# A change to a kernel

A Trainium2 kernel in raw Bass. Each change is traced through the code before it is run; then its result is given, and at the end why.

## The inputs

From the reference program:

~~~python
D_MODEL = 1024
BATCH = 1
SEQ = 256
DEPTH = 1
N_MEM = 256
ATTN_HEADS = 8
ATTN_HEAD_DIM = D_MODEL // 16
DILATED_PATTERNS = ((128, 1), (512, 4), (2048, 16))
RET_HEADS = 4
RET_QK_DIM = D_MODEL // 16
RET_V_DIM = D_MODEL // 8
RET_CHUNK = 128
RET_BASE_EXP = 5
ATTN_WIDTH = ATTN_HEADS * ATTN_HEAD_DIM
RET_QK_WIDTH = RET_HEADS * RET_QK_DIM
RET_V_WIDTH = RET_HEADS * RET_V_DIM
MIX_WIDTH = ATTN_WIDTH + RET_V_WIDTH
IN_PROJ_COLS = 3 * ATTN_WIDTH + 2 * RET_QK_WIDTH + 2 * RET_V_WIDTH
MEM_HEADS = 4
MEM_HEAD_DIM = D_MODEL // MEM_HEADS
N_GROUPS = 4
EXPERTS_PER_GROUP = 8
N_EXPERTS = N_GROUPS * EXPERTS_PER_GROUP
EXPERT_TOP_K = 2
EXPERT_FF = D_MODEL // 2
MOE_BLOCK = 128
NORM_EPS = 1e-6
GN_EPS = 1e-5
NEG_INF = -1e30
DEPTH_2 = 2
HEAD_DIM = 64
BLK = 128
GRID_W = 64
WIN_HEADS = 4
WIN_KV_HEADS = 2
WINDOW = 128
MLA_HEADS = 4
MLA_Q_RANK = 256
MLA_KV_RANK = 128
MLA_NOPE = 64
MLA_ROPE = 32
MLA_V = 64
AX_HEADS = 4
AX_KV_HEADS = 2
DIFF_HEADS = 4
DIFF_QK = 32
def setup_inputs(seed=0):
    out = dict(first_inputs(seed))
    for name, value in second_inputs(seed + 1).items():
        if name != "x":
            out[name + "_2"] = value
    return out
def setup_inputs(seed=0):
    import zlib
    import numpy as np
    out = dict(_drawn_inputs(seed))
    spreads = {}
    factors = {'attn_q_norm_w': 2.729,
     'mem_q_norm_w': 3.449,
     'mem_k_norm_w': 3.367,
     'win_sink_2': 8.0,
     'mla_q_norm_2': 8.0,
     'mla_kv_norm_2': 8.0,
     'ax_q_norm_2': 8.0,
     'ax_k_norm_2': 8.0,
     'diff_subln_2': 8.0}
    for name, (base, spread) in spreads.items():
        noise = np.random.default_rng([zlib.crc32(name.encode()), seed]).standard_normal(out[name].shape)
        drawn = base * np.exp(spread * noise) if base else spread * noise
        out[name] = jnp.asarray(drawn.astype(out[name].dtype))
    for name, factor in factors.items():
        out[name] = (out[name] * factor).astype(out[name].dtype)
    return out
~~~

## The kernel

This version passes the check below. Parts that the changes do not touch are left out, as marked.

~~~python
from contextlib import ExitStack
import numpy as np
import concourse.bass as bass
from concourse import mybir
F32 = mybir.dt.float32
F32R = mybir.dt.float32r
I32 = mybir.dt.int32
ALU = mybir.AluOpType
ACT = mybir.ActivationFunctionType
X = mybir.AxisListType.X
P = 128
S = 256
NT = S // P
D = 1024
KD = D // P
CH = 2048
# ... lines 17 to 20 left out
MH, MD = 4, 256
PROJ1 = 3 * AH * AD + 2 * RH * 64 + 2 * RH * RV
NE, EG, NG = 32, 8, 4
FE = 512
CAP = 32
TEAM = P // CAP
TEAMS = NE // TEAM
# ... lines 28 to 30 left out
DFF = 2816
FT = DFF // P
FTW = 3 * D
# ... lines 34 to 41 left out
N_CONST = 9
LROW = 384 + 4 + 128 + 2
DENSE1, DENSE2 = 32, 14
# ... lines 45 to 48 left out
def bc(ap, n):
    return ap.unsqueeze(len(ap.shape)).to_broadcast(list(ap.shape) + [n])
class Steps:
    def __init__(self, eng, sem):
        self.eng, self.sem, self.n, self.base = eng, sem, 0, 0
    def then(self, ins):
        ins.then_inc(self.sem, 1)
        self.n += 1
        return ins
    def sync(self):
        self.eng.wait_ge(self.sem, self.base + self.n)
    def link(self, ins):
        self.then(ins)
        self.sync()
# ... lines 63 to 65 left out
def build(nc, d_x, d_mem, d_w1, d_we, d_wf, d_w2, d_cT1, d_row1, d_wr, d_cT2, d_row2, d_ln, d_tab, d_bias, d_out):
    ctx = ExitStack()
    with ctx:
# ... lines 69 to 82 left out
        ident = sb("ident", [P, P])
        before = sb("before", [P, P])
# ... lines 85 to 103 left out
        xTh = at("xTh", xT_at, [P, KD, S], F32R)
# ... lines 105 to 107 left out
        proj = at("proj", work, [P, NT, PROJ1])
        xn = at("xn", work, [P, NT, D])
        mq = at("mq", work + 8192, [P, NT, D])
# ... lines 111 to 113 left out
        mv = at("mv", work + 45056, [P, NT, D])
        cat = at("cat", work + 53248, [P, NT, D])
        memt = at("memt", work + 53248, [P, NT, D])
        mk = at("mk", work + 53248, [P, NT, D])
        tmp = at("tmp", work + 61440, [P, D])
# ... lines 119 to 132 left out
        wh = [at(f"wh{i}", work + i * 4 * FTW, [P, FTW], F32R) for i in range(2)]
        wl = [at(f"wl{i}", work + (2 + i) * 4 * FTW, [P, FTW], F32R) for i in range(2)]
        xh = at("xh", work + 16 * FTW, [P, KD, S], F32R)
        xl = at("xl", work + 16 * FTW + 8192, [P, KD, S], F32R)
# ... lines 137 to 141 left out
        proj2 = at("proj2", work, [P, NT, PROJ2])
# ... lines 143 to 151 left out
        bank = [ctx.enter_context(nc.psum_tensor(f"bank{i}", [P, 512], F32)) for i in range(8)]
        def sem(name):
            return ctx.enter_context(nc.semaphore(name))
        first_in = sem("first_in")
        consts_in = sem("consts_in")
# ... lines 157 to 168 left out
        d_used = sem("d_used")
# ... lines 170 to 172 left out
        sumsq = sem("sumsq")
        var_ok = sem("var_ok")
        pow_ok = sem("pow_ok")
        pool_step = sem("pool_step")
        xn_ok = sem("xn_ok")
        t_src = sem("t_src")
        t_ps = sem("t_ps")
        t_out = sem("t_out")
        den_a = sem("den_a")
# ... lines 182 to 210 left out
        m_yA = sem("m_yA")
        m_yV = sem("m_yV")
# ... lines 213 to 218 stand in the diff
        wl_ok = sem("wl_ok")
        f_gu = sem("f_gu")
        f_sg = sem("f_sg")
        f_h = sem("f_h")
        f_dn = sem("f_dn")
# ... lines 224 to 235 left out
        ss, rs = small[:, 0:2], small[:, 4:6]
        ssq = small[:, 8:40].rearrange("p (t h) -> p t h", t=NT)
        rsq = small[:, 40:72].rearrange("p (t h) -> p t h", t=NT)
# ... lines 239 to 249 left out
        def tok(i):
            return slice(i * P, (i + 1) * P)
# ... lines 252 to 286 left out
        for h in range(4):
# ... lines 288 to 291 left out
            units2.append(Unit([q], [k], [proj2[:, t, c:c + 64] for t in range(NT)], 64 ** -0.5,
                               cat2[:, :, 512 + h * 64:512 + (h + 1) * 64]))
        for h in range(BH):
            q, _ = head_rows(qkT2, 10 + h, 0, BQ)
            _, k = head_rows(qkT2, 14 + h, 0, BQ)
            units2.append(Unit([q], [k], [vm[:, t, h, :] for t in range(NT)], BQ ** -0.5,
# ... lines 298 to 304 stand in the diff
            return range(v * FTW // CH, ((v + 1) * FTW - 1) // CH + 1)
        last_tile = {v % FSLOTS: v for v in range(FT)}
        D_AT = 9
        e_slot = [(DENSE1 + j) % SLOTS1 for j in range(SLOTS1)] + list(range(SLOTS1, SLOTS))
        dense_slot = [(D_AT + c) % SLOTS for c in range(DENSE2)]
        last_dense = {s: c for c, s in enumerate(dense_slot)}
        class Run:
            def __init__(self, slots, lands, parts, highs, used, high, low_v, low_p, t, th):
                self.slots, self.lands, self.parts, self.highs = slots, lands, parts, highs
                self.used, self.high, self.low_v, self.low_p, self.t, self.th = used, high, low_v, low_p, t, th
            def width(self, c):
# ... lines 316 to 318 left out
        def run1(r):
            first = [0, 8, 20, 24, 28]
# ... lines 321 to 325 left out
        runs1 = [run1(r) for r in range(5)]
        def run2(l, r):
            chunks = [range(0, PART2[3]), range(PART2[4], DENSE2)][r]
            land = [dense_ready(l, c) for c in chunks]
            done = l * (DENSE2 - 1) + DENSE1 + r * PART2[3]
            low_v = l * (DENSE2 - 5) + (DENSE1 - 10 + r * (PART2[3] - 2))
            return Run([s for s, _ in land], [v for _, v in land], [[(4, D), (8, D), (9, W3)], [(4, D)]][r], high2,
                       l * DENSE2 + (DENSE1 + chunks[0]), done, low_v, l * 4 + (10 + 2 * r),
                       l * T2 + (T1 + [4, 19][r]), l * 8 + (20 + 4 * r))
        def act_high(act, run, c):
# ... lines 336 to 341 stand in the diff
            eng.wait_ge(dh_ok, run.high + (c + 1))
            n, s = run.width(c), run.slots[c]
            eng.tensor_tensor(slot_r[s][:, 0:n], slot[s][:, 0:n], run.highs[c % 2][:, 0:n].bitcast(F32),
                              ALU.subtract).then_inc(dlp_ok if c < 2 else dlv_ok, 1)
        def act_high_T(act, run, weights=None):
            for j in range(4):
                act.wait_ge(t_ps, run.t + (j + 1))
                if weights is None:
                    ins = act.activation(xTh[:, 2 * j:2 * j + 2].rearrange("p k s -> p (k s)"), bank[4 + j][:], ACT.Copy)
                else:
                    for b in range(2):
                        k = 2 * j + b
                        ins = act.activation(xTh[:, k], bank[4 + j][:, b * S:(b + 1) * S], ACT.Copy,
                                             scale=weights[:, k:k + 1])
                ins.then_inc(th_ok, 1)
        def dve_low_T(dve, run, dst, weights=None):
# ... lines 358 to 375 left out
        def inverse_root(pool, dst):
            half = minus_half[:, 0:1]
            for _ in range(len(dst.shape) - 2):
                half = half.unsqueeze(1)
            pool.tensor_tensor(dst, dst, half.to_broadcast(list(dst.shape)), ALU.pow).then_inc(pow_ok, 1)
        LAST = {}
        for n_c, (e, c) in enumerate(TEAM_CHUNKS):
            LAST[e, "u" if c < 4 else "d"] = n_c + 1
        def load_turns(eng):
# ... lines 385 to 392 stand in the diff
                    ins = pe.matmul(bank[0][:, i * 64:i * 64 + NG + NE], xT[:, k, tok(i)], wr[:, k],
                                    start=(k == 0), stop=(k == KD - 1))
# ... lines 395 to 401 left out
            last = load_turns(pe)
# ... lines 403 to 467 left out
        def act_moe(act, st):
            act.wait_ge(r_ok, 1)
            act.activation(gs[:, 0:10], gs[:, 0:10], ACT.Exp).then_inc(r_ex, 1)
            last = load_turns(act)
# ... lines 472 to 495 left out
        def dve_moe(dve, st):
            dve_T(dve, xT, KD, 34, colw[:, 8])
            el, em, key = route[:, 0], route[:, 1], route[:, 2]
            first, second = route[:, 3], route[:, 4]
# ... lines 500 to 546 left out
            last = load_turns(dve)
# ... lines 548 to 586 left out
            ins.then_inc(x_ok, 1)
# ... lines 588 to 597 left out
        def layer_loads(sp):
            for p in range(2):
                sp.sem_inc(f_land[p], 16)
            with sp.Fori(0, LAYERS) as l:
                for f in range(2):
                    g = l * 2 + f
                    def tile(v, p):
                        sp.wait_ge(f_land[p], (g * (FT // 2) + v // 2 + 1) * 16)
                        sp.dma_start(ring[:, bass.ds(ring_tile(v), FTW)], d_wf[g * FT + v]).then_inc(f_land[p], 16)
                    for v in range(FSLOTS):
                        if f == 0:
                            sp.wait_ge(wl_ok, g * FFN_W + (2 * last_tile[v] + 2))
                        else:
                            sp.wait_ge(d_used, l * DENSE2 + (DENSE1 + 1 + max(last_dense[s] for s in chunks_in(v))))
                        tile(v, v % 2)
                    with sp.Fori(FSLOTS // 2, FT // 2) as i:
                        for p in range(2):
                            sp.wait_ge(wl_ok, g * FFN_W + i * 4 + (2 * p + FFN_W + 2 - 2 * FSLOTS))
                            sp.wait_ge(f_land[p], (g * (FT // 2) + i + 1) * 16)
                            sp.dma_start(ring[:, bass.ds(ring_tile(i * 2 + p), FTW)],
                                         d_wf[g * FT + i * 2 + p]).then_inc(f_land[p], 16)
                    if f == 0:
                        for c in range(DENSE2):
                            s = dense_slot[c]
                            if c < SLOTS:
                                sp.wait_ge(wl_ok, g * FFN_W + (FFN_W + 2 * max(last_tile[q] for q in tiles_in(s)) + 2))
# ... lines 624 to 640 stand in the diff
            if f == 0:
# ... lines 642 to 648 stand in the diff
            pe.wait_ge(t_out, tb + 4)
            def up(t, p):
                pe.wait_ge(wl_ok, g * FFN_W + t * 2 + (FFN_W + 1))
                for m in range(2):
                    for k in range(KD):
                        cols = slice(k * 2 * P + m * P, k * 2 * P + (m + 1) * P)
                        for n, (w, v) in enumerate(((wh, xh), (wh, xl), (wl, xh))):
# ... lines 656 to 662 stand in the diff
                    for v, w in ((hh, wh), (hl, wh), (hh, wl)):
                        for c in range(2):
# ... lines 665 to 670 stand in the diff
                for p in range(2):
                    up(i * 2 + (p + 1), 1 - p)
# ... lines 673 to 679 stand in the diff
            for j in range(4):
                act.wait_ge(t_ps, tb + (j + 1))
                act.activation(xh[:, 2 * j:2 * j + 2].rearrange("p k s -> p (k s)"), bank[4 + j][:], ACT.Copy)\
# ... lines 683 to 685 left out
            def high(t, p, down):
                cols = slice(2 * D, FTW) if down else slice(0, 2 * D)
                n = cols.stop - cols.start
                act.activation(wh[p][:, cols], ring[:, bass.ds(ring_tile(t) + cols.start, n)], ACT.Copy).then_inc(wh_ok, 1)
            def landed(t, half, p):
                act.wait_ge(f_land[p], (g * (FT // 2) + half + 2) * 16)
            def silu(t, p):
                act.wait_ge(f_gu, g * FT + t + 1)
                act.activation(sg[:, p], bank[4 + p][:, 0:S], ACT.Silu).then_inc(f_sg, 1)
            def down_free(t):
                act.wait_ge(f_dn, g * (FT + 1) + t + 1)
# ... lines 697 to 712 left out
        def dve_ffn(dve, st, l, f):
            g = l * 2 + f
            tb = l * T2 + (T1 + (0 if f == 0 else T2 - 4))
            for j in range(4):
                dve.wait_ge(t_ps, tb + (j + 1))
# ... lines 718 to 721 left out
            def low(t, half, p, down):
                cols = slice(2 * D, FTW) if down else slice(0, 2 * D)
                n = cols.stop - cols.start
                dve.wait_ge(wh_ok, g * FFN_W + t * 2 + (2 if down else 1))
                dve.tensor_tensor(wl[p][:, cols], ring[:, bass.ds(ring_tile(t) + cols.start, n)],
                                  wh[p][:, cols].bitcast(F32), ALU.subtract).then_inc(wl_ok, 1)
            def hidden(t, p):
                dve.wait_ge(f_sg, g * FT + t + 1)
                dve.tensor_tensor(hf[:, p], sg[:, p], bank[4 + p][:, S:2 * S], ALU.mult).then_inc(f_hv, 1)
                dve.wait_ge(f_hv, (g * FT + t) * 2 + 1)
                dve.tensor_copy(hh[p][:], hf[:, p]).then_inc(f_hv, 1)
                dve.wait_ge(f_hv, (g * FT + t) * 2 + 2)
# ... lines 734 to 737 left out
            st.then(dve.tensor_scalar(x[:], x[:], ALPHA, None, ALU.mult))
            with dve.Fori(0, FT // 2 - 1) as i:
                for p in range(2):
                    hidden(i * 2 + p, p)
                    low(i * 2 + (p + 1), 0, 1 - p, True)
                    low(i * 2 + (p + 2), 0, p, False)
# ... lines 744 to 761 stand in the diff
            st.then(dve.tensor_copy(nrd[:, 0, 0:1], bn[:, 0, 0, 0:1]))
            for i in range(NT):
                st.then(dve.bn_aggr(mean[:, i], bn[:, i].rearrange("p c k -> p (c k)")))
            st.sync()
            dve.tensor_scalar(rs, mean[:, :, 1], 1.0, EPS2, ALU.mult, ALU.add).then_inc(var_ok, 1)
            dve.wait_ge(ln_in, (l * 3 + n + 1) * 16)
            for i in range(NT):
                st.then(dve.scalar_tensor_tensor(x[:, i], x[:, i], mean[:, i, 0:1], ln[:, 0], ALU.subtract, ALU.mult))
            st.sync()
            dve.wait_ge(pow_ok, l * POW2 + (POW1 + [1, 4, 5][n]))
            for i in range(NT):
                ins = dve.scalar_tensor_tensor(x[:, i], x[:, i], rs[:, i:i + 1], ln[:, 1], ALU.mult, ALU.add)
                if i < NT - 1:
                    ins.then_inc(x0_ok, 1)
            ins.then_inc(x_ok, 1)
        CQ = B0
        def pe_layers(pe, tokens):
            with pe.Fori(0, LAYERS) as l:
# ... lines 780 to 786 stand in the diff
                        pe.wait_ge(den_a, l * 3 + 7)
                        pe.wait_ge(den_v, l * 3 + 7)
                    pe_part(pe, run2(l, 0), n, xTl2, n)
                pe.wait_ge(den_a, l * 3 + 8)
                pe.wait_ge(t_src, l * 2 + 5)
                pe_T(pe, [[proj2[:, i, CQ + b * P:CQ + (b + 1) * P] for i in range(NT)] for b in range(3)], tb + 4)
                pe.wait_ge(t_out, tb + 6)
                s, value = dense_ready(l, PART2[3])
                pe.wait_ge(d_land[s], value)
                pe.wait_ge(den_a, l * 3 + 9)
# ... lines 797 to 802 left out
                ins.then_inc(d_used, 1)
# ... lines 804 to 806 left out
                pe.wait_ge(t_out, tb + 11)
                def between(u):
                    if 1 <= u < 5:
# ... lines 810 to 812 left out
                        if j >= 2:
                            pe.wait_ge(t_out, tb + (10 + j))
# ... lines 815 to 818 left out
                        ins.then_inc(t_ps, 1)
                    if u == 13:
                        pe.wait_ge(t_out, tb + 15)
# ... lines 822 to 825 left out
                pe.wait_ge(t_src, l * 2 + 6)
                pe_T(pe, tokens(cat2), tb + 15)
                pe.wait_ge(t_out, tb + 19)
                pe_part(pe, run2(l, 1), 0, xTl2, 0)
                pe_ffn(pe, l, 1, tokens)
        def act_layers(act, st):
            with act.Fori(0, LAYERS) as l:
                act.wait_ge(x_ok, l * 3 + 3)
# ... lines 834 to 837 left out
                act.wait_ge(x_ok, l * 3 + 4)
                act.dma_start(bias[:].rearrange("p h t s -> p (h t s)"), d_bias[1]).then_inc(bias_in, 16)
                tb = l * T2 + (T1 + 4)
                used = l * DENSE2 + DENSE1
                run = run2(l, 0)
                act.wait_ge(f_dn, (l * 2 + 1) * (FT + 1))
                act_high(act, run, 0)
# ... lines 845 to 852 stand in the diff
                act.wait_ge(d_used, used + PART2[4])
                for i in range(NT):
                    ins = act.activation(qm[:, i].rearrange("p h d -> p (h d)"), bank[i][:, 0:BH * BQ], ACT.Copy)
                ins.then_inc(c_a, 1)
                run = run2(l, 1)
                def between(u):
                    if u == 6:
                        act.wait_ge(t_ps, tb + 15)
# ... lines 861 to 864 left out
                act.wait_ge(t_src, l * 2 + 6)
# ... lines 866 to 870 left out
        def dve_layers(dve, st):
            before_layers = st.n
            with dve.Fori(0, LAYERS) as l:
                st.base, st.n = l * DVE_PAD + before_layers, 0
                dve_ffn(dve, st, l, 0)
                tb = l * T2 + (T1 + 4)
                used = l * DENSE2 + DENSE1
# ... lines 878 to 884 left out
                dve.tensor_reduce(lam2, prod, X, ALU.add).then_inc(lam_in, 1)
                def squares():
                    dve.wait_ge(den_a, l * 3 + 7)
# ... lines 888 to 933 left out
                dve.wait_ge(d_used, used + PART2[4])
# ... lines 935 to 943 left out
                def between(u):
                    if 1 <= u < 5:
                        j = u - 1
                        dve.wait_ge(t_ps, tb + (12 + j))
                        dve.tensor_copy(qkT2[0:BQ, 10 + 2 * j:12 + 2 * j, :],
                                        bank[6 + j % 2][0:BQ].rearrange("p (b s) -> p b s", b=2)).then_inc(t_out, 1)
                    if u == 13:
# ... lines 951 to 954 left out
                        dve.tensor_scalar(rsq[:, :, 0:4], ssq[:, :, 0:4], 1.0 / 64, EPS2, ALU.mult, ALU.add).then_inc(var_ok, 1)
                    if u == 15:
                        dve.wait_ge(pow_ok, l * POW2 + (POW1 + 3))
                        st.link(dve.tensor_scalar(rsq[:, :, 0:4], rsq[:, :, 0:4], row2[:, 517:518], None, ALU.mult))
                        for i in range(NT):
                            od = cat2[:, i, 768:1024].rearrange("p (h d) -> p h d", h=4)
                            ins = dve.tensor_tensor(od, od, bc(rsq[:, i, 0:4], 64), ALU.mult)
                            if i < NT - 1:
                                st.link(ins)
                        ins.then_inc(t_src, 1)
                dve_units(dve, st, units2, lg2, l * UNITS2 + UNITS1, old=1, between=between)
                run = run2(l, 1)
# ... lines 967 to 974 stand in the diff
        def pool_layers(pool, st):
            before_layers = st.n
            def rotate(x1, x2, cos, sin, y1, y2, t):
                st.then(pool.tensor_tensor(t[0], x1, cos, ALU.mult))
                st.then(pool.tensor_tensor(t[1], x2, sin, ALU.mult))
                st.then(pool.tensor_tensor(t[2], x1, sin, ALU.mult))
# ... lines 981 to 989 left out
            with pool.Fori(0, LAYERS) as l:
                st.base, st.n = l * POOL_PAD + before_layers, 0
                pool.wait_ge(var_ok, l * VAR2 + (VAR1 + 1))
# ... lines 993 to 995 left out
                pool.wait_ge(var_ok, l * VAR2 + (VAR1 + 2))
# ... lines 997 to 1031 left out
        def _(sp):
# ... lines 1033 to 1039 left out
            for t in (before, ones, iota, rel, desc, rope):
                n = int(np.prod(t.shape[1:]))
                dst = t[:] if len(t.shape) == 2 else t[:].rearrange(
# ... lines 1043 to 1053 left out
            if STOP <= 2:
                sp.wait_ge(x_ok, STOP)
# ... lines 1056 to 1058 left out
            def expert_chunk(turn, j):
                e, c = TEAM_CHUNKS[j]
                src = d_we[((turn % TEAMS) * TEAM + e) * 6 + c]
                s = e_slot[j % SLOTS]
                sp.dma_start(slot[s], src).then_inc(e_land[s], 16)
            for j in range(SLOTS):
                sp.wait_ge(d_used, min(DENSE1 - SLOTS1 + j + 1, DENSE1))
                expert_chunk(0, j)
            last = load_turns(sp)
# ... lines 1068 to 1074 left out
            for j in range(SLOTS, 2 * SLOTS):
                sp.wait_ge(e_used, last * 24 + (j - SLOTS + 1))
                expert_chunk(last, j)
            if STOP <= 3:
                sp.wait_ge(x_ok, STOP)
# ... lines 1080 to 1082 left out
            sp.wait_ge(e_used, last * 24 + 24)
            layer_loads(sp)
            sp.wait_ge(x_ok, 3 + 3 * LAYERS)
            sp.dma_start(d_out.rearrange("(t p) d -> p t d", p=P), x[:]).then_inc(out_done, 16)
            sp.wait_ge(out_done, 16)
        def pe_T(pe, srcs, base, rows=P, credit=0):
            for j in range(0, len(srcs), 2):
                n = j // 2
                if n >= 4:
                    pe.wait_ge(t_out, base + (n - 3))
                for b, src in enumerate(srcs[j:j + 2]):
# ... lines 1094 to 1102 stand in the diff
                if c < 2:
                    pe.wait_ge(dlp_ok, run.low_p + (c + 1))
                else:
                    pe.wait_ge(dlv_ok, run.low_v + (c - 1))
# ... lines 1107 to 1124 stand in the diff
                ins = act.activation(dst[:, c0:c1], bank[sel + c0 // 512][:, 0:c1 - c0], ACT.Copy)
            ins.then_inc(den_a, 1)
        def evac_dve(dve, n, base_used, dst, width=D):
            dve.wait_ge(d_used, base_used)
            sel = 4 * (n % 2) + 2
            for c0 in range(0, width, 512):
                c1 = min(c0 + 512, width)
                ins = dve.tensor_copy(dst[:, c0:c1], bank[sel + c0 // 512][:, 0:c1 - c0])
            ins.then_inc(den_v, 1)
        def dve_T(dve, dst, nblocks, base, weights=None, rows=P):
            for j in range(0, nblocks, 2):
                b = min(2, nblocks - j)
                dve.wait_ge(t_ps, base + (j // 2 + 1))
                src = bank[4 + (j // 2) % 4][0:rows, 0:b * S].rearrange("p (b s) -> p b s", b=b)
# ... lines 1139 to 1186 left out
        def act_units(act, units, lg, n0, old=0, between=None):
            for u, unit in enumerate(units):
# ... lines 1189 to 1194 left out
                for i in range(NT):
                    if unit.bias is None:
                        src, dst, scale = bank[b][:, i * S:(i + 1) * S], lg[:, b, i, 0:S], unit.scale
                    else:
                        w = S + (unit.sink is not None)
                        src = dst = lg[:, b, i, 0:w]
                        scale = 1.0
                    ins = act.activation(dst, src, ACT.Exp, bias=nmax[:, b, i:i + 1], scale=scale,
                                         accum_out=den[:, b, i:i + 1])
# ... lines 1204 to 1210 left out
        def dve_logits(dve, st, u, n, unit, lg, old):
# ... lines 1212 to 1216 left out
            src = bank[b][:].rearrange("p (i s) -> p i s", i=NT)
# ... lines 1218 to 1227 left out
        def dve_output(dve, st, u, n, unit):
# ... lines 1229 to 1231 left out
            src = bank[4 + b][:, 0:NT * unit.dv].rearrange("p (i d) -> p i d", i=NT)
# ... lines 1233 to 1244 left out
        def dve_units(dve, st, units, lg, n0, old=0, between=None):
# ... lines 1246 to 1274 left out
        POW_NORM = [1, 2, 9, 11]
# ... lines 1276 to 1280 left out
        def _(pool):
            st = Steps(pool, pool_step)
            st.link(pool.memset(minus_half[:], -0.5))
            def rows(k):
                pool.wait_ge(sumsq, k + 1)
                power(pool, st, rs, ss, 1.0 / D, EPS1)
            def heads(k, n, width):
                pool.wait_ge(var_ok, k)
# ... lines 1289 to 1295 left out
            heads(1, MH, MD)
# ... lines 1297 to 1299 left out
            for h in range(RH):
                pool.wait_ge(var_ok, 3 + h)
# ... lines 1302 to 1307 stand in the diff
                return
            rows(3)
# ... lines 1310 to 1313 left out
        def _(pe):
            pe.wait_ge(first_in, 32)
            pe.wait_ge(z_ok, 1)
            def tokens(t):
                return [[t[:, i, b * P:(b + 1) * P] for i in range(NT)] for b in range(KD)]
            pe.wait_ge(xn_ok, 1)
# ... lines 1320 to 1323 left out
            pe.wait_ge(den_a, 2)
            pe.wait_ge(den_v, 2)
            pe.wait_ge(xn_ok, 2)
            pe_T(pe, tokens(xn), 4)
            pe.wait_ge(t_src, 1)
            pe.wait_ge(t_out, 8)
            pe_T(pe, tokens(mk), 8)
            for n in (2, 3, 4):
                if n == 3:
                    pe.wait_ge(t_out, 12)
                if n == 4:
                    pe.wait_ge(den_a, 3)
                    pe.wait_ge(den_v, 3)
                pe_part(pe, runs1[1], n - 2, xTl1, n)
            pe.wait_ge(den_a, 5)
            pe.wait_ge(t_src, 2)
# ... lines 1340 to 1343 left out
            def between(u):
                if u < 2 * RH:
                    if u % 2 == 1:
                        pe_ret_values(pe, u // 2)
                    elif u > 0:
                        pe_ret_scores(pe, u // 2)
            pe.wait_ge(consts_in, 16 * N_CONST)
            pe_units(pe, units1[:AH], lg1, 0, between=between)
            pe.wait_ge(t_src, 3)
            pe_T(pe, tokens(cat), 18)
            pe.wait_ge(t_out, 22)
# ... lines 1355 to 1367 stand in the diff
            pe.wait_ge(o_ok, UNITS1)
            pe_T(pe, tokens(cat), 30)
# ... lines 1370 to 1373 left out
            pe_moe(pe, tokens)
# ... lines 1375 to 1378 left out
        def _(act):
            st = Steps(act, act_step)
            def norm(k, src, dst):
                for i in range(NT):
                    ins = act.activation(tmp[:], src[:, i], ACT.Square, accum_out=ss[:, i:i + 1])
                    if i < NT - 1:
                        st.link(ins)
                ins.then_inc(sumsq, 1)
                act.wait_ge(pow_ok, POW_NORM[k])
# ... lines 1388 to 1393 stand in the diff
            for c in range(2):
                act_high(act, runs1[0], c)
            act_high_T(act, runs1[0], colw[:, 0])
            for c in range(2, 4):
                act_high(act, runs1[0], c)
# ... lines 1399 to 1410 stand in the diff
            act.wait_ge(lgam, 3)
            act.activation(lt[:, 3], lt[:, 2], ACT.Ln).then_inc(lgam, 1)
            act.wait_ge(den_v, 5)
            act.wait_ge(den_a, 5)
            act.activation(proj[:, :, 2560:3072], proj[:, :, 2560:3072], ACT.Silu).then_inc(gate_ok, 1)
# ... lines 1416 to 1423 left out
                act_high(act, runs1[2], c)
            act_units(act, units1[:AH], lg1, 0, between=between)
# ... lines 1426 to 1442 stand in the diff
            act_high_T(act, runs1[4])
            for c in range(2, 4):
# ... lines 1445 to 1452 stand in the diff
            act_layers(act, st)
        @block.vector
        def _(dve):
            st = Steps(dve, dve_step)
            dve.sem_inc(wl_ok, 2 * FT)
            dve.memset(zeros[:], 0.0).then_inc(z_ok, 1)
            def head_squares(src, heads, width):
                for i in range(NT):
                    t = tmp[:, 0:heads * width].rearrange("p (h w) -> p h w", h=heads)
                    st.link(dve.tensor_tensor(t, src[i], src[i], ALU.mult))
                    ins = dve.tensor_reduce(ssq[:, i, 0:heads], t, X, ALU.add)
                    if i < NT - 1:
                        st.link(ins)
                ins.then_inc(var_ok, 1)
            def head_scale(k, src, heads, width, post):
                dve.wait_ge(pow_ok, k)
                for i in range(NT):
                    ins = dve.tensor_tensor(src[i], src[i], bc(rsq[:, i, 0:heads], width), ALU.mult)
# ... lines 1471 to 1486 stand in the diff
                low(dve, runs1[0], c)
            evac_dve(dve, 0, PART1[1], mk[:, 1])
            low(dve, runs1[0], 5)
            dve.wait_ge(den_a, 1)
            dve.wait_ge(den_v, 1)
            mk_heads = [mk[:, i].rearrange("p (h w) -> p h w", h=MH) for i in range(NT)]
            head_squares(mk_heads, MH, MD)
# ... lines 1494 to 1499 left out
            dve.wait_ge(consts_in, 16 * N_CONST)
# ... lines 1501 to 1505 left out
            def project(c):
                low(dve, runs1[1], c)
                if c == 5:
                    dve.wait_ge(den_a, 3)
# ... lines 1510 to 1518 left out
            dve.tensor_scalar(lt[:, 2], lt[:, 1], 1.0, None, ALU.add).then_inc(lgam, 1)
# ... lines 1520 to 1523 left out
            def exponents(h):
# ... lines 1525 to 1527 left out
                dve.scalar_tensor_tensor(dec[:, h % 2], rel[:, 1], lgm[:, RH + h:RH + h + 1], dec[:, h % 2],
                                         ALU.mult, ALU.add).then_inc(rd_in, 1)
# ... lines 1530 to 1534 left out
            def ret_out(h):
# ... lines 1536 to 1543 left out
                ins.then_inc(var_ok, 1)
                dve.wait_ge(pow_ok, 5 + h)
# ... lines 1546 to 1562 left out
            dve.wait_ge(ro_ok, RH)
            dve.wait_ge(o_ok, AH)
            dve.tensor_tensor(cat[:, :, 512:1024], cat[:, :, 512:1024], proj[:, :, 2560:3072], ALU.mult).then_inc(t_src, 1)
# ... lines 1566 to 1589 stand in the diff
            if STOP <= 3:
                return
            dve_layers(dve, st)
def lay_out(a):
    f32 = np.float32
    a = {k: np.asarray(v) for k, v in a.items()}
    def chunks(w, widths):
        out, c = [], 0
        for n in widths:
            per = CH // n if n == D else KD
# ... lines 1600 to 1610 left out
    down = a["w_exp_down"][0].reshape(NE, 2, 2, P, D).transpose(0, 1, 3, 2, 4).reshape(NE, 2, P, CH)
# ... lines 1612 to 1687 left out
~~~

## The check

Each version is built for the chip and then run in the instruction-level simulator with its race detector on. The run must end, and the outputs must be finite and agree with the reference within bounds. A version can fail by a data race, a semaphore race, a deadlock, NaN or inf, wrong values, a read of memory that it has not written, or a refusal by the build. The simulator fills memory that was never written with NaN and refuses most reads of bytes that still belong to an earlier tile.

## Change 1, to the kernel above

~~~diff
--- before.py
+++ after.py
@@ -213,6 +213,11 @@
         m_sc = sem("m_sc")
         x_ok = sem("x_ok")
         x0_ok = sem("x0_ok")
+        half_ok = sem("half_ok")
+        fhalf_ok = sem("fhalf_ok")
+        xn1_ok = sem("xn1_ok")
+        sq_a = sem("sq_a")
+        mq_a = sem("mq_a")
         xh_ok = sem("xh_ok")
         xl_ok = sem("xl_ok")
         wh_ok = sem("wh_ok")
@@ -298,7 +303,7 @@
                                cat2[:, :, 256 + h * 64:256 + (h + 1) * 64]))
         PART1 = [0, 4, 8, 12, 16, 20, 24, 28, 32]
         PART2 = [0, 4, 8, 9, 10, 14]
-        COPY1 = [1, 2, 3, 4, 5, 5, 6, 6]
+        X01 = 2
         def tiles_in(s):
             return range(s * CH // FTW, ((s + 1) * CH - 1) // FTW + 1)
         def chunks_in(v):
@@ -336,6 +341,8 @@
             act.wait_ge(d_land[run.slots[c]], run.lands[c])
             if c >= 2:
                 act.wait_ge(d_used, run.used + (c - 1))
+            elif run is not runs1[0]:
+                act.wait_ge(d_used, run.used)
             n = run.width(c)
             act.activation(run.highs[c % 2][:, 0:n], slot[run.slots[c]][:, 0:n], ACT.Copy).then_inc(dh_ok, 1)
         def low(eng, run, c):
@@ -385,8 +392,7 @@
             eng.wait_ge(n_ok, 1)
             return eng.value_load(last_turn[0:1, 0:1], min_val=TEAMS - 1, max_val=TEAMS * (S // CAP) - 1)
         def pe_moe(pe, tokens):
-            pe.wait_ge(xn_ok, 4)
-            pe_T(pe, tokens(xn), 34)
+            pe_tiles_T(pe, xn, 34, (xn_ok, 4), (xn1_ok, 2))
             pe.wait_ge(t_out, 38)
             for i in range(NT):
                 for k in range(KD):
@@ -624,17 +630,6 @@
                             else:
                                 sp.wait_ge(d_used, l * DENSE2 + (DENSE1 + c - SLOTS + 1))
                             sp.dma_start(slot[s], d_w2[l * DENSE2 + c]).then_inc(d_land[s], 16)
-        def pe_x_T(pe, first, both, base):
-            for i in range(NT):
-                if i == 0:
-                    pe.wait_ge(x0_ok, first)
-                else:
-                    pe.wait_ge(x_ok, both)
-                for b in range(KD):
-                    ins = pe.transpose(bank[4 + b // 2][:, (b % 2) * S + i * P:(b % 2) * S + (i + 1) * P],
-                                       x[:, i, b * P:(b + 1) * P], ident[:])
-                    if i == NT - 1 and b % 2 == 1:
-                        ins.then_inc(t_ps, 1)
         def pe_ffn(pe, l, f, tokens):
             g = l * 2 + f
             tb = l * T2 + (T1 + (0 if f == 0 else T2 - 4))
@@ -642,7 +637,7 @@
                 pe.wait_ge(x_ok, l * 3 + 3)
                 pe_T(pe, tokens(x), tb)
             else:
-                pe_x_T(pe, l * 3 + 2, l * 3 + 5, tb)
+                pe_tiles_T(pe, x, tb, (x0_ok, l * 3 + (X01 + 2)), (x_ok, l * 3 + 5))
             for b in range(4):
                 ins = pe.matmul(bank[b][:], zeros[:, 0:P], zeros[:], start=True, stop=False, skip_group_check=True)
             ins.then_inc(f_dn, 1)
@@ -656,7 +651,7 @@
                             ins = pe.matmul(bank[4 + p][:, m * S:(m + 1) * S], w[p][:, cols], v[:, k],
                                             start=(k == 0 and n == 0), stop=(k == KD - 1 and n == 2))
                 ins.then_inc(f_gu, 1)
-            def down(t, p):
+            def down(t, p, last=False):
                 pe.wait_ge(f_h, g * FT + t + 1)
                 pe.wait_ge(wl_ok, g * FFN_W + t * 2 + (FFN_W + 2))
                 for i in range(NT):
@@ -665,6 +660,8 @@
                             ins = pe.matmul(bank[2 * i + c][:], v[p][:, tok(i)],
                                             w[p][:, 2 * D + c * 512:2 * D + (c + 1) * 512],
                                             start=False, stop=False, skip_group_check=True)
+                    if last and i == 0:
+                        ins.then_inc(fhalf_ok, 1)
                 ins.then_inc(f_dn, 1)
             up(0, 0)
             with pe.Fori(0, FT // 2 - 1) as i:
@@ -673,7 +670,7 @@
                     down(i * 2 + p, p)
             up(FT - 1, 1)
             down(FT - 2, 0)
-            down(FT - 1, 1)
+            down(FT - 1, 1, last=True)
         def act_ffn(act, l, f):
             g = l * 2 + f
             tb = l * T2 + (T1 + (0 if f == 0 else T2 - 4))
@@ -744,18 +741,17 @@
             hidden(FT - 2, 0)
             low(FT - 1, 0, 1, True)
             hidden(FT - 1, 1)
-            dve.wait_ge(f_dn, (g + 1) * (FT + 1))
-            layer_norm(dve, st, l, 2 * f, 0.5)
+            layer_norm(dve, st, l, 2 * f, 0.5, (fhalf_ok, g + 1), (f_dn, (g + 1) * (FT + 1)))
         def load_ln(act, l, n):
             act.dma_start(ln[:].rearrange("p a d -> p (a d)"), d_ln[l * 3 + n]).then_inc(ln_in, 16)
-        def layer_norm(dve, st, l, n, scale):
+        def layer_norm(dve, st, l, n, scale, *waits):
             st.sync()
             for i in range(NT):
+                dve.wait_ge(*waits[i])
                 for c in range(2):
                     part = x[:, i, c * 512:(c + 1) * 512]
                     st.then(dve.scalar_tensor_tensor(part, bank[2 * i + c][:], scale, part, ALU.mult, ALU.add))
-            st.sync()
-            for i in range(NT):
+                st.sync()
                 for c in range(2):
                     st.then(dve.bn_stats(bn[:, i, c], x[:, i, c * 512:(c + 1) * 512]))
             st.sync()
@@ -780,7 +776,7 @@
                 pe_ffn(pe, l, 0, tokens)
                 tb = l * T2 + (T1 + 4)
                 used = l * DENSE2 + DENSE1
-                pe_x_T(pe, l * 3 + 1, l * 3 + 4, tb)
+                pe_tiles_T(pe, x, tb, (x0_ok, l * 3 + (X01 + 1)), (x_ok, l * 3 + 4))
                 pe.wait_ge(t_out, tb + 4)
                 for n in range(3):
                     if n == 2:
@@ -845,8 +841,7 @@
                 act_high(act, run, 1)
                 act_high_T(act, run)
                 stream(lambda c: act_high(act, run, c), run, 2,
-                       [lambda n=n, width=width: evac_act(act, n, used + PART2[n + 1], 0,
-                                                          proj2[:, 0, n * D:n * D + width], width)
+                       [lambda n=n, width=width: evac_act(act, n, l * 4 + (9 + n), proj2[:, 0, n * D:n * D + width], width)
                         for n, width in enumerate((D, D, W3))])
                 act.wait_ge(lam_in, l + 1)
                 act.activation(lam2, lam2, ACT.Exp).then_inc(lam_ex, 1)
@@ -967,8 +962,7 @@
                 dve_low_T(dve, run, xTl2, colw2[:, 0:KD])
                 low(dve, run, 2)
                 low(dve, run, 3)
-                dve.wait_ge(d_used, used + DENSE2)
-                layer_norm(dve, st, l, 1, 1.0)
+                layer_norm(dve, st, l, 1, 1.0, (half_ok, l * 4 + 12), (d_used, used + DENSE2))
                 dve_ffn(dve, st, l, 1)
                 st.sync()
                 st.pad(DVE_PAD)
@@ -1094,9 +1088,16 @@
                     for i in range(NT):
                         ins = pe.transpose(bank[4 + n % 4][0:rows, b * S + i * P:b * S + (i + 1) * P], src[i], ident[:])
                 ins.then_inc(t_ps, 1)
+        def pe_tiles_T(pe, src, base, wait0, wait1):
+            for i, (ready, value) in enumerate((wait0, wait1)):
+                pe.wait_ge(ready, value)
+                for b in range(KD):
+                    ins = pe.transpose(bank[4 + b // 2][:, (b % 2) * S + i * P:(b % 2) * S + (i + 1) * P],
+                                       src[:, i, b * P:(b + 1) * P], ident[:])
+                    if i == NT - 1 and b % 2 == 1:
+                        ins.then_inc(t_ps, 1)
         def pe_part(pe, run, part, xl, n):
             sel = 4 * (n % 2)
-            k = 0
             end, width = run.parts[part]
             first = run.parts[part - 1][0] if part else 0
             for c in range(first, end):
@@ -1107,18 +1108,22 @@
                 per = KD // (end - first)
                 wh, wl = (w[:, 0:per * width].rearrange("p (k n) -> p k n", k=per)
                           for w in (run.highs[c % 2], slot_r[run.slots[c]]))
-                for kk in range(per):
-                    for i in range(NT):
-                        for m, (v, w) in enumerate(((xTh, wh), (xTh, wl), (xl, wh))):
-                            for c0 in range(0, width, 512):
-                                c1 = min(c0 + 512, width)
-                                ins = pe.matmul(bank[sel + 2 * i + c0 // 512][:, 0:c1 - c0], v[:, k, tok(i)],
-                                                w[:, kk, c0:c1], start=(k == 0 and m == 0),
-                                                stop=(k == KD - 1 and m == 2))
-                    k += 1
+                steps = [(kk, i) for kk in range(per) for i in range(NT)]
+                if c == end - 1:
+                    steps.sort(key=lambda s: s[1])
+                for kk, i in steps:
+                    k = (c - first) * per + kk
+                    for m, (v, w) in enumerate(((xTh, wh), (xTh, wl), (xl, wh))):
+                        for c0 in range(0, width, 512):
+                            c1 = min(c0 + 512, width)
+                            ins = pe.matmul(bank[sel + 2 * i + c0 // 512][:, 0:c1 - c0], v[:, k, tok(i)],
+                                            w[:, kk, c0:c1], start=(k == 0 and m == 0),
+                                            stop=(k == KD - 1 and m == 2))
+                    if c == end - 1 and (kk, i) == (per - 1, 0):
+                        ins.then_inc(half_ok, 1)
                 ins.then_inc(d_used, 1)
-        def evac_act(act, n, base_used, copied, dst, width=D):
-            act.wait_ge(d_used, base_used)
+        def evac_act(act, n, parts, dst, width=D):
+            act.wait_ge(half_ok, parts)
             sel = 4 * (n % 2)
             for c0 in range(0, width, 512):
                 c1 = min(c0 + 512, width)
@@ -1302,6 +1307,7 @@
                 power(pool, st, rs, mean[:, :, 1], 1.0, GN_EPS)
             rows(2)
             lows(runs1[3])
+            pool.wait_ge(sq_a, 1)
             heads(7, MH, MD)
             lows(runs1[4])
             if STOP <= 2:
@@ -1355,13 +1361,13 @@
             pe_part(pe, runs1[2], 0, xTl1, 0)
             if STOP == 1:
                 return
-            pe.wait_ge(xn_ok, 3)
-            pe_T(pe, tokens(xn), 22)
+            pe_tiles_T(pe, xn, 22, (xn_ok, 3), (xn1_ok, 1))
             pe.wait_ge(t_out, 26)
             if STOP == 1:
                 return
             pe_part(pe, runs1[3], 0, xTl1, 0)
             pe.wait_ge(t_src, 4)
+            pe.wait_ge(mq_a, 1)
             pe_T(pe, tokens(mq), 26)
             pe.wait_ge(t_out, 30)
             pe_units(pe, units1[AH:], lg1, AH, old=1)
@@ -1388,6 +1394,15 @@
                 for i in range(NT):
                     ins = act.activation(dst[:, i], src[:, i], ACT.Copy, scale=rs[:, i:i + 1])
                 ins.then_inc(xn_ok, 1)
+            def norm_tile(k):
+                for i in range(NT):
+                    act.wait_ge((x0_ok, x_ok)[i], k - 1)
+                    ins = act.activation(tmp[:], x[:, i], ACT.Square, accum_out=ss[:, i:i + 1])
+                    if i < NT - 1:
+                        st.link(ins)
+                ins.then_inc(sumsq, 1)
+                act.wait_ge(pow_ok, POW_NORM[k])
+                act.activation(xn[:, 0], x[:, 0], ACT.Copy, scale=rs[:, 0:1]).then_inc(xn_ok, 1)
             act.wait_ge(mem_in, 16)
             norm(0, memt, memt)
             act.wait_ge(first_in, 32)
@@ -1399,12 +1414,12 @@
             act.wait_ge(consts_in, 16 * N_CONST)
             norm(1, x, xn)
             stream(lambda c: act_high(act, runs1[0], c), runs1[0], 4,
-                   [lambda: evac_act(act, 0, PART1[1], 0, mk[:, 0]), lambda: evac_act(act, 1, PART1[2], 0, mv[:, 0])])
+                   [lambda: evac_act(act, 0, 1, mk[:, 0]), lambda: evac_act(act, 1, 2, mv[:, 0])])
             act_high(act, runs1[1], 0)
             act_high_T(act, runs1[1], colw[:, 1])
             act_high(act, runs1[1], 1)
             stream(lambda c: act_high(act, runs1[1], c), runs1[1], 2,
-                   [lambda n=n: evac_act(act, n, PART1[n + 1], 0, proj[:, 0, (n - 2) * D:(n - 1) * D])
+                   [lambda n=n: evac_act(act, n, n + 1, proj[:, 0, (n - 2) * D:(n - 1) * D])
                     for n in (2, 3, 4)])
             act.wait_ge(lgam, 1)
             act.activation(lt[:, 1], lt[:, 0], ACT.Exp).then_inc(lgam, 1)
@@ -1426,17 +1441,25 @@
             act_high_T(act, runs1[2], colw[:, 5])
             for c in range(2, 4):
                 act_high(act, runs1[2], c)
-            act.wait_ge(d_used, PART1[6])
+            norm_tile(2)
             act_high(act, runs1[3], 0)
-            act.wait_ge(x_ok, 1)
-            norm(2, x, xn)
             act_high(act, runs1[3], 1)
             act_high_T(act, runs1[3], colw[:, 6])
             for c in range(2, 4):
                 act_high(act, runs1[3], c)
             if STOP == 1:
                 return
-            evac_act(act, 0, PART1[7], 0, mq[:, 0])
+            evac_act(act, 0, 7, mq[:, 0])
+            for h in range(MH):
+                ins = act.activation(tmp[:, h * MD:(h + 1) * MD], bank[h // 2][:, h % 2 * MD:(h % 2 + 1) * MD],
+                                     ACT.Square, accum_out=ssq[:, 0, h:h + 1])
+            ins.then_inc(sq_a, 1)
+            act.wait_ge(pow_ok, 10)
+            act.wait_ge(den_a, 6)
+            for h in range(MH):
+                head = mq[:, 0, h * MD:(h + 1) * MD]
+                ins = act.activation(head, head, ACT.Copy, scale=rsq[:, 0, h:h + 1])
+            ins.then_inc(mq_a, 1)
             for c in range(2):
                 act_high(act, runs1[4], c)
             act_units(act, units1[AH:], lg1, AH, old=1)
@@ -1445,8 +1468,7 @@
                 act_high(act, runs1[4], c)
             if STOP <= 2:
                 return
-            act.wait_ge(x_ok, 2)
-            norm(3, x, xn)
+            norm_tile(3)
             act_moe(act, st)
             if STOP <= 3:
                 return
@@ -1471,16 +1493,22 @@
                     if i < NT - 1:
                         st.link(ins)
                 ins.then_inc(post, 1)
-            def residual(n, base_used, post_value):
-                dve.wait_ge(d_used, base_used)
-                for i in range(NT):
+            def residual(parts, k):
+                dve.wait_ge(consts_in, 16 * N_CONST)
+                for i in range(NT):
+                    if i == 0:
+                        dve.wait_ge(half_ok, parts)
+                    else:
+                        dve.wait_ge(d_used, PART1[parts])
                     for j in range(2):
-                        ins = dve.tensor_tensor(x[:, i, j * 512:(j + 1) * 512], bank[4 * (n % 2) + 2 * i + j][:],
+                        ins = dve.tensor_tensor(x[:, i, j * 512:(j + 1) * 512], bank[2 * i + j][:],
                                                 x[:, i, j * 512:(j + 1) * 512], ALU.add)
-                        if i + j < 2:
-                            st.then(ins)
-                st.sync()
-                ins.then_inc(x_ok, 1)
+                        if j == 0:
+                            st.link(ins)
+                    ins.then_inc((x0_ok, x_ok)[i], 1)
+                dve.wait_ge(x_ok, k - 1)
+                dve.wait_ge(pow_ok, POW_NORM[k])
+                dve.tensor_scalar(xn[:, 1], x[:, 1], rs[:, 1:2], None, ALU.mult).then_inc(xn1_ok, 1)
             dve.wait_ge(first_in, 32)
             dve_low_T(dve, runs1[0], xTl1, colw[:, 0])
             for c in range(2, 5):
@@ -1566,24 +1594,26 @@
             dve_low_T(dve, runs1[2], xTl1, colw[:, 5])
             for c in range(2, 4):
                 low(dve, runs1[2], c)
-            residual(0, PART1[6], 1)
+            residual(6, 2)
             if STOP == 1:
                 return
             dve_low_T(dve, runs1[3], xTl1, colw[:, 6])
             for c in range(2, 4):
                 low(dve, runs1[3], c)
             evac_dve(dve, 0, PART1[7], mq[:, 1])
-            dve.wait_ge(den_a, 6)
             dve.wait_ge(den_v, 6)
-            mq_heads = [mq[:, i].rearrange("p (h w) -> p h w", h=MH) for i in range(NT)]
-            head_squares(mq_heads, MH, MD)
-            head_scale(10, mq_heads, MH, MD, t_src)
+            head = mq[:, 1].rearrange("p (h w) -> p h w", h=MH)
+            squares = proj[:, 1, D:2 * D].rearrange("p (h w) -> p h w", h=MH)
+            st.link(dve.tensor_tensor(squares, head, head, ALU.mult))
+            dve.tensor_reduce(ssq[:, 1, 0:MH], squares, X, ALU.add).then_inc(var_ok, 1)
+            dve.wait_ge(pow_ok, 10)
+            dve.tensor_tensor(head, head, bc(rsq[:, 1, 0:MH], MD), ALU.mult).then_inc(t_src, 1)
             dve_T(dve, mqT, KD, 26, colw[:, 7])
             dve_units(dve, st, units1[AH:], lg1, AH, old=1)
             dve_low_T(dve, runs1[4], xTl1)
             for c in range(2, 4):
                 low(dve, runs1[4], c)
-            residual(0, PART1[8], 2)
+            residual(8, 3)
             if STOP <= 2:
                 return
             dve_moe(dve, st)
~~~

### Trace

1. Hunks in diff order.
- Five semaphores: `half_ok`, `fhalf_ok`, `xn1_ok`, `sq_a`, `mq_a`.
- `COPY1` goes; `X01 = 2` comes.
- `act_high`: chunks 0 and 1 of every run but `runs1[0]` wait `d_used >= run.used`.
- `pe_moe`, `pe_ffn`, `pe_layers`, the `xn` transpose at 22: `pe_tiles_T`, one wait per token tile, banks 4 to 7.
- `down(..., last=True)`: `fhalf_ok` after tile 0.
- `layer_norm`: a wait per tile, `bn_stats` inside the tile loop.
- `pe_part`: last chunk tile-major, `half_ok` after tile 0; `evac_act` waits on it.
- Pool waits `sq_a`; PE waits `mq_a`.
- ACT: `norm_tile`, squares and scale of `mq[:, 0]`.
- DVE: `residual` per tile, writes `xn[:, 1]`; `mq[:, 1]` squares go to `proj[:, 1, D:2 * D]`.

2. Count of `half_ok`. `pe_part` runs for `runs1[0]` twice (1, 2), `runs1[1]` three times (3, 4, 5), then `runs1[2]`, `[3]`, `[4]` (6, 7, 8). Per layer: 9, 10, 11 for `run2(l, 0)` and 12 for `run2(l, 1)`, four per layer. The waits are 1, 2, n+1 for n = 2..4, 6, 7, 8, `l * 4 + (9 + n)` and `l * 4 + 12`. All agree.

3. Order in `pe_part`. With per = 2 the last chunk gives (0,0), (1,0), (0,1), (1,1). `(kk, i) == (1, 0)` signals, and k = (c - first)*2 + kk, so k = 7 with m = 2 is done for tile 0. For the W3 part, per = 8 in one chunk: k = 0..7 for tile 0, then again for tile 1, each in its own bank pair, so `start` at k = 0 clears only its own banks. `d_used` sits on a later instruction. The Trainium skill says matmuls complete in program order, so the signal covers tile 0.

4. Does the early ACT evacuation collide? ACT reads sel+0 and sel+1 while PE writes sel+2 and sel+3: separate banks. Could the destination lie on operands PE still reads, such as `xTl1`? `proj` is 24576 bytes from `work`, and `mq[:, 0]` is bytes 8192..12288. Bytes around it are written by the n = 2 and n = 3 evacuations during later matmuls of the same run, and an 8192-byte operand cannot fit between. `mv` stays live through later runs that use `xTl1`. Closed by liveness.

5. What did the old `d_used` wait in `evac_act` also protect? The `highs` buffers of the next run. For `runs1[1]`, `act_high` chunk 0 now waits 8, `runs1[3]` waits 24, `runs1[4]` waits 28; those match `first = [0, 8, 20, 24, 28]`. For layers, `used` is 14l+32 and 14l+42. Each is reached by PE work that precedes the new run, so no cycle forms.

6. `residual(6, 2)`. Tile 0 waits `half_ok` 6, adds banks 0 and 1; j = 0 is linked, j = 1 raises `x0_ok` to 1. Tile 1 waits `d_used` PART1[6] = 24 and raises `x_ok` to 1. The second call waits 8 and 32 and gives 2 and 2. ACT `norm_tile(2)` waits `x0_ok` 1, then `x_ok` 1; `norm_tile(3)` waits 2 and 2. Correct.

7. Deadlock question: DVE waits `pow_ok` 9, from Pool `rows(2)`, from `sumsq` 3, from ACT after `x_ok` 1, which DVE has already raised. `lows(runs1[3])` on Pool comes after `rows(2)`. The second time `pow_ok` is 11 after `lows(runs1[4])`, whose ACT highs precede `norm_tile(3)`. No cycle.

8. `rs` and `xn`. DVE reads `rs[:, 1:2]` after `pow_ok` 9. The next write of `rs` is `rows(3)` behind `sumsq` 4, behind `x_ok` 2, which DVE raises later in its strict FIFO. `xn[:, 1]` occupies `proj[:, 0, 1024:2048]`; its PE readers precede chunk 23 on PE, which `d_used` 24 covers. PE transposes tile 1 only after `xn1_ok` 1 or 2, one increment per residual. `xn_ok` stays one per norm.

9. Banks 4 to 7 in `pe_tiles_T` at 22: `xn_ok` 3 still implies `x_ok` 1, since ACT waits both before `sumsq`. The guard against earlier readers is as strong as before. `t_ps` is raised four times, on b = 1, 3, 5, 7 of tile 1, matching four readers.

10. `x0_ok` in layers: two residual increments, then three per layer. After norm 0 it is 3l+3, after norm 1 it is 3l+4. The waits are `l * 3 + (X01 + 1)` and `l * 3 + (X01 + 2)`. `x_ok` remains 3l+4 and 3l+5. Before the change the first wait was l*3+1, so the MoE raises no `x0_ok`.

11. `mq` norm. ACT squares read banks 0 and 1 in [P, 256] halves: h = 0, 1 in bank 0, h = 2, 3 in bank 1. They write disjoint quarters of `tmp`; DVE no longer uses `tmp` there. `ssq[:, 0]` is covered by `sq_a`, `ssq[:, 1]` by `var_ok` 7, and Pool waits both before raising `pow_ok` 10. ACT's own `wait_ge(den_a, 6)` is met: 5 earlier evacuations plus this one. PE waits `t_src` 4 and `mq_a` 1 before reading `mq` and before reusing banks 0 to 3.

12. Is the DVE square scratch free? `proj[:, 1, 1024:2048]` starts at byte 12288 + 4096 = 16384, just past `mq` at 8192..16384. Old readers of `proj` ended with attention, before `d_used` 24. It is written and linked before the reduce. Any later tile that DVE fills, `mqT` included, follows `pow_ok` 10, after the reduce signalled. The declarations of neighbouring tiles are left out; `mk`'s transpose had to survive while `proj` was live, so it cannot share these bytes.

13. `fhalf_ok`: one per `pe_ffn`, so g+1 holds. `last` signals after all three products on banks 0 and 1. Tile 1 waits `f_dn` (g+1)*(FT+1): one clear plus FT downs. `st.sync()` after the adds orders `bn_stats`, and the sync after the loop precedes `bn_aggr`. The number of `st.then` calls per norm is unchanged, so `DVE_PAD` still holds.

14. Operands: ACT Copy with a [P, 1] scale, Square with `accum_out` and PSUM input, and DVE tensor_scalar with a [P, 1] operand are allowed forms. Five semaphores are small against the 256 on the core, of which some are reserved.

15. Forecast: no fault appears in the printed lines. The riskiest new access is ACT refilling `highs` after its earlier evacuation, closed by `act.wait_ge(d_used, run.used)`; the second is the DVE scratch in `proj`, closed by liveness. The version is expected to pass.

Verdict before the run: it passes the check (chance of passing: 89 in 100).

### Result

The version passed the check.

## Why change 1 passed

A near version read memory that it had not written, or went out of bounds:

~~~text
RuntimeError: Attempt to read data for sbuf tensor mq_77 (id: 34) accessed memory that's potentially conflicting with
  - proj_75 (line 71, 
~~~

From that version to this one:

~~~diff
--- before.py
+++ after.py
@@ -1604,5 +1604,5 @@
             dve.wait_ge(den_v, 6)
             head = mq[:, 1].rearrange("p (h w) -> p h w", h=MH)
-            squares = proj[:, 1, 0:D].rearrange("p (h w) -> p h w", h=MH)
+            squares = proj[:, 1, D:2 * D].rearrange("p (h w) -> p h w", h=MH)
             st.link(dve.tensor_tensor(squares, head, head, ALU.mult))
             dve.tensor_reduce(ssq[:, 1, 0:MH], squares, X, ALU.add).then_inc(var_ok, 1)
~~~

The tightest new placement is the DVE scratch for the squares of `mq[:, 1]`. `proj` starts at `work`. With `PROJ1` = 3072 (the reference's `IN_PROJ_COLS`, and the slice `2560:3072`), a token row takes 12288 bytes, so `proj[:, 1]` starts at 12288. `mq` starts at `work + 8192` with 4096 bytes per token tile, so `mq[:, 1]` is 12288..16384.

The passing line, `squares = proj[:, 1, D:2 * D]`, covers 16384..20480 and begins exactly where `mq` ends. The squares therefore leave `head` intact for the final multiply by `rsq[:, 1, 0:MH]`.

The near version's `proj[:, 1, 0:D]` covers 12288..16384, the very bytes of `head`. The first `tensor_tensor` would replace the values by their squares under the name `proj`. The message names a read of `mq` as conflicting with `proj`. The next printed DVE read through `mq` is likely the refused one: the multiply after `pow_ok` 10. The message does not name the instruction. On a chip this would scale squares instead of values (not run).

The rule comes from the check's text and the message: the simulator refuses most reads, under the old name, of bytes last written under another overlapping tensor. `st.link` orders the accesses but cannot restore overwritten values.

The trace in hindsight. The trace closed the real risk. Step 12 decided it: it put the scratch at byte 16384, "just past `mq` at 8192..16384", and the recount agrees. Step 15 then says "closed by liveness" of that scratch; the offset in step 12 is what keeps it off `mq`, and liveness covers only its other neighbours. Step 12 rests on left-out declarations for those neighbours, the transposes of `mk` and `mq` among them, and step 4 on the unseen place of `xTl1`. The pass settles both doubts for the paths and inputs that the check ran, and nothing more.

To carry over. When a change borrows part of a wide overlaid tensor as scratch, compute the slice's byte range and compare it with every tensor still to be read, the operand being squared first.
